# A change to a kernel

A Trainium2 kernel in raw Bass for eight cores. Each change is traced through the code before it is run; then its result is given, and at the end why.

## The inputs

From the reference program:

~~~python
D_MODEL = 1024
BATCH = 8
SEQ = 2048
DEPTH = 2
D_MIX = D_MODEL
HEAD_DIM = 64
D_CONV = D_MIX // 4
D_SGU = D_MIX // 4
SGU_HEADS = D_SGU // HEAD_DIM
D_SB = D_MIX - D_CONV - D_SGU
SB_HEADS = D_SB // HEAD_DIM
D_IN = 2 * D_CONV + 2 * D_SGU + 3 * D_SB
CONV_K = 31
CHUNK = 128
Q_BLOCK = 128
FFN_CONV_K = 3
D_FF = ((8 * D_MODEL // 3 + 127) // 128) * 128
EPS = 1e-6
def setup_inputs(seed: int = 0) -> dict:
    key = jax.random.key(seed)
    ks = jax.random.split(key, 20)
    f32 = jnp.float32
    def nrm(k, shape, scale):
        return jax.random.normal(k, shape, f32) * scale
    return {
        "x": nrm(ks[0], (BATCH, SEQ, D_MODEL), 1.0),
        "g_mix": 1.0 + nrm(ks[1], (DEPTH, D_MODEL), 0.02),
        "w_in": nrm(ks[2], (DEPTH, D_MODEL, D_IN), D_MODEL ** -0.5),
        "conv_w": nrm(ks[3], (DEPTH, CONV_K, D_CONV), CONV_K ** -0.5),
        "conv_b": nrm(ks[4], (DEPTH, D_CONV), 0.02),
        "conv_ln_g": 1.0 + nrm(ks[5], (DEPTH, D_CONV), 0.02),
        "conv_ln_b": nrm(ks[6], (DEPTH, D_CONV), 0.02),
        "sgu_ln_g": 1.0 + nrm(ks[7], (DEPTH, D_SGU), 0.02),
        "sgu_ln_b": nrm(ks[8], (DEPTH, D_SGU), 0.02),
        "sgu_w": nrm(ks[9], (DEPTH, SGU_HEADS, CHUNK, CHUNK), 0.5 * CHUNK ** -0.5),
        "sgu_b": 1.0 + nrm(ks[10], (DEPTH, SGU_HEADS, CHUNK), 0.02),
        "g_out": 1.0 + nrm(ks[11], (DEPTH, D_MIX), 0.02),
        "w_out": nrm(ks[12], (DEPTH, D_MIX, D_MODEL), D_MIX ** -0.5),
        "g_ffn": 1.0 + nrm(ks[13], (DEPTH, D_MODEL), 0.02),
        "w_up": nrm(ks[14], (DEPTH, D_MODEL, 2 * D_FF), D_MODEL ** -0.5),
        "ffn_conv_w": nrm(ks[15], (DEPTH, FFN_CONV_K, 2 * D_FF), FFN_CONV_K ** -0.5),
        "ffn_conv_b": nrm(ks[16], (DEPTH, 2 * D_FF), 0.02),
        "w_down": nrm(ks[17], (DEPTH, D_FF, D_MODEL), D_FF ** -0.5),
        "g_final": 1.0 + nrm(ks[18], (D_MODEL,), 0.02),
    }
~~~

## The kernel

This version passes the check below. Parts that the changes do not touch are left out, as marked.

~~~python
import contextlib
from dataclasses import dataclass
import numpy as np
import ml_dtypes
import concourse.bass as bass
import concourse.mybir as mybir
from concourse.bass_utils import run_bass_kernel_spmd
F32 = mybir.dt.float32
F32R = mybir.dt.float32r
F16 = mybir.dt.float16
BF16 = mybir.dt.bfloat16
AF = mybir.ActivationFunctionType
ALU = mybir.AluOpType
L = 2
S = 2048
D = 1024
DFF = 2816
NQ = 4 * L
EPS = 1e-6
NEG = -30000.0
U_MAX = 2.0 ** 60
PV_CW = 0
PV_CB = 62
PV_LG = 64
PV_LB = 66
PV_GO = 68
PV_GM = 76
PV_GF = 84
PV_GL = 92
PV_FW = 100
PV_FB = 232
PV_SG = 276
PV_SB = 278
NPV = 280
ZB, WB, AVB = 0, 2, 4
DENSE = (5, 6, 7)
NU, NL, NP, NA, NSQ = 4, 3, 2, 2, 3
NG = 4
NTAP = 62
WIN_COLS = ((256, 384, 0, 128), (512, 640, 768, 896), (1536, 1664, 1792, 1920), (2048, 2176, 2304, 2432),
            (1024, 1152, 1280, 1408))
@dataclass
class Slot:
    bank: int
    before: int
    full: int
    after: int
@dataclass
# ... lines 49 to 66 left out
class Plan:
    def __init__(self):
# ... lines 69 to 87 left out
        self.att_in = {}
        self.down = {}
        self.xl_of = {}
        self.late = []
        self.late_bank = None
        self.sum = None
    def flush_sum(self):
        if self.sum:
            self.add("sum", **self.sum)
        self.sum = None
    def flush(self):
        for kind, f in self.late:
            self.steps.append((kind, f))
        self.late = []
        self.late_bank = None
    def add(self, kind, **f):
        self.steps.append((kind, f))
# ... lines 105 to 115 left out
    def spare(self, bank):
        s = Slot(bank, self.free[bank], self.full[bank], self.free[bank] + 1)
        self.free[bank] += 1
        return s
    def hold(self):
        s = self.slot(False)
        self.held.add(s.bank)
        return s
    def take(self, kind, l, col):
        n, r = len(self.jobs), len(self.ring)
        if n in (3, 4):
            self.jobs.append(Job(n, 1, kind, l, col, None, None, True))
            return n
        prev = self.ring[r - 3] if r >= 3 else None
        self.jobs.append(Job(r % 3, r // 3 + 1, kind, l, col, prev, None, n < 3))
        self.ring.append(self.jobs[n])
        return n
    def square(self, kind, first, last, slot, **f):
        self.flush_sum()
        self.add(kind, sq=self.n_sq, **f)
        self.sum = dict(sq=self.n_sq, slot=slot, first=first, last=last)
        self.n_sq += 1
    def rs(self, row, slot, scale, done):
        self.flush_sum()
        self.add("rs", row=row, r=self.n_rs, prev=self.rs_done[row], slot=slot, sq=self.n_sq, scale=scale)
        self.rs_done[row] = done
        self.held.discard(slot.bank)
        self.n_rs += 1
        return self.n_rs
def norm_steps(p, q, which, source, slot=None):
    s = slot or p.hold()
    for m in range(8):
# ... lines 148 to 160 left out
def load_panel(p, q, kind):
    p.add("xload", q=q, what=kind, h=p.n_h, xst=p.n_xst)
    p.n_p1 += 1
    return ("landed", p.n_p1)
def norm_in_steps(p, q, src):
    yield from norm_steps(p, q, "mix", src)
def fin_steps(p):
    for n in range(3):
        yield from norm_steps(p, 4 + n, "fin", ("spare", n), p.spare(ZB + n % 2))
        if n == 0:
            p.add("xfload", q=6, n=2)
        yield
def win_steps(p, q):
# ... lines 174 to 178 left out
    for c in range(5):
        n = p.take("in", l, c)
        for i in range(4):
# ... lines 182 to 192 left out
            yield
def sgu_steps(p, q):
    p.add("sg0", q=q)
    yield
    p.add("sg1", q=q)
    yield
    p.add("sg2", q=q)
    yield
    ms = [p.slot(), p.slot()]
    p.add("sg3", q=q, slots=ms)
    p.add("sg4", q=q, slots=ms)
    yield
    s = p.hold()
    for c in range(2):
        p.square("sg5", c == 0, c == 1, s, q=q, c=c)
    yield
    r = p.rs(1, s, 1.0 / 256, ("ysgu", 2 * (q + 1)))
    yield
    p.add("sg7", q=q, r=r, wout=p.wout.get(q - 1))
    yield
def conv_steps(p, q, parts):
    for i in range(parts):
        p.add("conv", q=q, lo=NTAP * i // parts, hi=NTAP * (i + 1) // parts)
        yield
def conv_tail_steps(p, q):
    p.add("ct0", q=q, slot=p.slot())
    yield
    s = p.hold()
    for c in range(2):
        p.square("ct1", c == 0, c == 1, s, q=q, c=c)
    yield
    r = p.rs(1, s, 1.0 / 256, ("ct", 6 * q + 4))
    yield
    p.add("ct3", q=q, r=r)
    yield
    p.add("ct4", q=q)
    s = p.hold()
    for c in range(2):
        p.square("ct5", c == 0, c == 1, s, q=q, c=c)
    yield
    r = p.rs(1, s, 1.0 / 256, ("yconv", 2 * (q + 1)))
    yield
    p.add("ct6", q=q, r=r, wout=p.wout.get(q - 1))
    yield
def yc_steps(p, q):
    s = p.hold()
    for k in range(4):
        p.square("yc0", k == 0, k == 3, s, q=q, k=k)
    yield
    r = p.rs(1, s, 1.0 / 512, ("yatt", 4 * (q + 1)))
    yield
    p.add("yc2", q=q, r=r, wout=p.wout.get(q - 1))
    yield
# ... lines 246 to 255 left out
def ffn_up_steps(p, q):
    l = q // 4
    p.add("hfix", q=q)
    need = p.n_h
    batch = []
    for gg in range(11):
        n = p.take("up", l, gg)
        for pi in range(2):
            g = 2 * gg + pi
            for which in range(2):
                s = p.slot()
                p.jobs[n].last = s
                p.h_last = s
                p.add("up", q=q, g=g, which=which, pi=pi, job=n, slot=s, need=need, xl=p.n_xl)
                p.flush()
                p.late_bank = s.bank
                p.late = [("taps", dict(q=q, g=g, which=which, slot=s))]
                if which == 1:
                    batch.append(g)
                    if len(batch) == 2:
                        p.late.append(("silu", dict(q=q, gs=tuple(batch))))
                        for b in batch:
                            p.late.append(("mult", dict(q=q, g=b, down=p.down.get(q - 1) if b == 0 else None)))
                        batch = []
                yield 8
    p.flush()
def ffn_down_steps(p, q):
    l = q // 4
    p.down[q] = []
    final = q == NQ - 1
    p.xl_of[q] = []
    store = None
    if not final:
        p.add("xlload", q=q, m=0, n=p.n_xl, xst=q + 1)
    for m in range(8):
        n = p.take("down", l, m)
        s = p.slot()
        p.jobs[n].last = s
        p.down[q].append(s)
        k = p.n_xl
        p.add("down", q=q, m=m, job=n, slot=s, n=k, final=final)
        if not final:
            p.n_xl += 1
            if store is not None:
                p.add("xlstore", **store)
            if m < 7:
                p.add("xlload", q=q, m=m + 1, n=p.n_xl, xst=q + 1)
            store = dict(q=q, m=m, n=k, slot=s)
            p.xl_of[q].append(k)
        yield 22
    if not final:
        p.add("xlstore", **store)
def att_beats(p, q):
    J = q % 4
    tiles = []
    for hp in range(4):
        for kb in range(4 * J + 3, -1, -1):
            tiles.append(Tile(p.n_tile, hp, kb, 128 * max(0, kb - 4 * J), kb == 4 * J + 3, kb == 0, p.n_pair))
            p.n_tile += 1
        p.n_pair += 1
    n = len(tiles)
    need = p.att_in[q]
    def z(i):
        p.add("zu", q=q, t=tiles[i], need=need["kq"] if i == 0 else ())
        p.add("clamp", t=tiles[i])
    z(0)
    p.add("zl", t=tiles[0])
    z(1)
    for i in range(n):
        p.add("w", t=tiles[i])
        if i + 1 < n:
            p.add("zl", t=tiles[i + 1])
        if i + 2 < n:
            z(i + 2)
        p.add("a", t=tiles[i])
        if i:
            p.add("v", q=q, t=tiles[i - 1], need=need["v"] if i == 1 else ())
            if tiles[i - 1].last:
                p.add("ycev", q=q, t=tiles[i - 1])
        yield
    p.add("v", q=q, t=tiles[n - 1], need=())
    p.add("ycev", q=q, t=tiles[n - 1])
    yield
def run(gen):
    for _ in gen:
        pass
def chain(*gens):
    for g in gens:
        yield from g
def due(total, k, n):
    return total * (k + 1) // n - total * k // n
def make_plan():
    p = Plan()
    casts = iter([(0, i) for i in range(5, 26)] + [(1, i) for i in range(26)])
    att = [att_beats(p, q) for q in range(NQ)]
    left = [16 * (q % 4 + 1) + 1 for q in range(NQ)]
    ahead = [round(0.16 * n) if q else 0 for q, n in enumerate(left)]
    n_beat = [0]
    def cast_next(after=None):
        li = next(casts, None)
        if li is not None:
            p.add("cast", l=li[0], i=li[1], after=after)
    def beats(q, n):
        for _ in range(min(n, left[q]) if q < NQ else 0):
            next(att[q])
            left[q] -= 1
            n_beat[0] += 1
            if n_beat[0] % (2 if q == 1 else 3) == 0:
                cast_next()
            if left[q] == 0:
                run(att[q])
    p.add("setup", l=0, slot=p.slot())
    src = load_panel(p, 0, "in")
    run(norm_in_steps(p, 0, src))
    src = load_panel(p, 1, "in")
    p.add("keep")
    conv = conv_steps(p, 0, 31)
    for k, _ in enumerate(win_steps(p, 0)):
        if k >= 7:
            next(conv)
        if k % 4 == 3:
            cast_next(3 if k < 4 else 4 if k < 8 else 5 + k // 4 - 2)
    for q in range(NQ):
        more = q + 1 < NQ
        extra = chain(sgu_steps(p, q), conv, conv_tail_steps(p, q))
        n_extra = 20
        total = left[q]
        if more:
            share_a = round(total * (0.2 if q != 3 else 0))
            share_d = round(total * (0.42 if q != 3 else 0.5))
        else:
            share_a, share_d = 0, round(total * 0.42)
        if q == 0:
            nxt = norm_in_steps(p, 1, src)
            share_a = 5
            for k in range(n_extra):
                next(extra, None)
                if k >= 8:
                    next(nxt, None)
                beats(0, due(total - share_a, k, n_extra))
            run(extra)
            run(nxt)
        else:
            share_u = total - share_a - share_d
            ups = ffn_up_steps(p, q - 1)
            for k in range(44):
                next(ups)
                for _ in range(due(n_extra, k, 44)):
                    next(extra, None)
                if q == 1 and k % 4 == 0:
                    cast_next()
                if k == 4 and more:
                    src = load_panel(p, q + 1, "in")
                beats(q, due(share_u, k, 44))
            run(ups)
            run(extra)
            nxt = norm_in_steps(p, q + 1, src) if more else iter(())
            beats(q, 1)
            for k, _ in enumerate(ffn_down_steps(p, q - 1)):
                for _ in range(2):
                    next(nxt, None)
                beats(q, due(share_d - 1, k, 8))
            run(nxt)
        src = load_panel(p, q, "re")
        yc = yc_steps(p, q)
        conv = iter(())
        if more:
            conv = conv_steps(p, q + 1, 31)
            for k, _ in enumerate(win_steps(p, q + 1)):
                if k >= 7:
                    next(conv)
                if 8 <= k < 15:
                    beats(q, due(share_a, k - 8, 7))
                if k == 7 and q == 3 or k == 14:
                    beats(q, left[q])
                if k > 15:
                    next(yc, None)
                if q == 3 and k == 5:
                    p.add("setup", l=1, slot=p.slot())
                if q == 0 and k in (5, 13):
                    cast_next()
        beats(q, left[q])
        run(yc)
        p.wout[q] = []
        if not more:
            for n in range(2):
                p.add("xfload", q=4 + n, n=n)
        nf = norm_steps(p, q, "ffn", ("wout", p.wout[q]))
        for k, _ in enumerate(wout_steps(p, q)):
            next(conv, None)
            if k:
                next(nf)
                beats(q + 1, due(ahead[q + 1] if more else 0, k, 9))
        next(nf)
        next(conv, None)
        next(nf)
        if more:
            beats(q + 1, due(ahead[q + 1], 8, 9))
        run(nf)
        if more:
            p.add("xst", q=q, slots=p.wout[q])
            p.n_xst += 1
    fin = fin_steps(p)
    for k, _ in enumerate(ffn_up_steps(p, NQ - 1)):
        if k % 15 >= 4:
            next(fin, None)
    for _ in ffn_down_steps(p, NQ - 1):
        next(fin, None)
    run(fin)
    run(norm_steps(p, NQ - 1, "fin", ("down", p.down[NQ - 1])))
    return p
def build():
    nc = bass.Bass("TRN2", target_bir_lowering=False)
    x_d = nc.dram_tensor("x", [4, 128, 8, 512], F32, kind="ExternalInput").ap()
    w_in_d = nc.dram_tensor("w_in", [L, 5, 128, 4096], F32, kind="ExternalInput").ap()
    w_out_d = nc.dram_tensor("w_out", [L, 2, 128, 4096], F32, kind="ExternalInput").ap()
    w_up_d = nc.dram_tensor("w_up", [L, 11, 128, 4096], F32, kind="ExternalInput").ap()
    w_down_d = nc.dram_tensor("w_down", [L, 8, 128, 2816], F32, kind="ExternalInput").ap()
    sgu_w_d = nc.dram_tensor("sgu_w", [L, 128, 4, 128], F32, kind="ExternalInput").ap()
    pvec_d = nc.dram_tensor("pvec", [L, 128, NPV], F32, kind="ExternalInput").ap()
    bs_d = nc.dram_tensor("bs", [L, 128, 2, 128], F32, kind="ExternalInput").ap()
    cb_d = nc.dram_tensor("cbf", [128, 256], BF16, kind="ExternalInput").ap()
    ch_d = nc.dram_tensor("cf16", [128, 256], F16, kind="ExternalInput").ap()
    cf_d = nc.dram_tensor("cf32", [128, 256], F32, kind="ExternalInput").ap()
    out_d = nc.dram_tensor("out", [4, 128, 8, 512], F32, kind="ExternalOutput").ap()
    xs_d = nc.dram_tensor("xs", [4, 128, 8, 512], F32, kind="Internal").ap()
    s_in_d = nc.dram_tensor("s_in", [L, 5, 128, 4096], BF16, kind="Internal").ap()
    s_out_d = nc.dram_tensor("s_out", [L, 2, 128, 4096], BF16, kind="Internal").ap()
    s_up_d = nc.dram_tensor("s_up", [L, 11, 128, 4096], BF16, kind="Internal").ap()
    s_down_d = nc.dram_tensor("s_down", [L, 8, 128, 2816], BF16, kind="Internal").ap()
    def weights(kind, l, i):
        if kind == "in":
            return w_in_d[l, i], s_in_d[l, i], i
        if kind == "out":
            return w_out_d[l, i], s_out_d[l, i], 5 + i
        if kind == "up":
            return w_up_d[l, i], s_up_d[l, i], 7 + i
        return w_down_d[l, i], s_down_d[l, i], 18 + i
    ALL_TILES = [("in", i) for i in range(5)] + [("out", i) for i in range(2)] + [("up", i) for i in range(11)] + [
        ("down", i) for i in range(8)]
    plan = make_plan()
    jobs = plan.jobs
    off = [16512]
    def alloc(name, shape, dt, at=None):
        size = int(np.prod(shape[1:])) * (4 if dt in (F32, F32R) else 2)
        size = (size + 31) // 32 * 32
        o = off[0] if at is None else at
        if at is None:
            off[0] += size
        assert o + size <= 229344, (name, o, size)
        return nc.alloc_sbuf_tensor_at(name, list(shape), dt, offset=o)
    cbf = alloc("cbf_sb", [128, 256], BF16)
    cf16 = alloc("cf16_sb", [128, 256], F16)
# ... lines 509 to 528 left out
    at = [alloc("at%d" % i, [128, 2, 512], BF16) for i in range(NA)]
    gv = [alloc("gv%d" % i, [128, 2, 512], F32) for i in range(NG)]
    halo = alloc("halo", [128, 2, 22, 2], F32)
    hfix = alloc("hfix", [128, 2, 22, 2], F32)
# ... lines 533 to 535 left out
    rs = [alloc("rs%d" % i, [128, 512], F32) for i in range(2)]
    yc = alloc("yc", [128, 4, 512], F32)
    vg_at = off[0]
    vg = alloc("vg", [128, 4, 256], F32)
# ... lines 540 to 547 left out
    triR = cf16[:, 128:256]
    ones32 = cf32[:, 0:128]
    triu = cf32[:, 128:256]
    ps = nc.alloc_psum_tensor("ps", [128, 4096], F32)
    def bank(b):
        return ps[:, 512 * b:512 * b + 512]
    def banks2(b, c0):
        return ps[:, 512 * b:512 * b + 1024].rearrange("p (h c) -> p h c", h=2)[:, :, c0:512]
    def xl(q, n):
        return gv[(22 * q + 18 + n % 2) % NG][:, 0, :]
    def wview(n):
        job = jobs[n]
        if job.kind == "down":
            return wb[job.place][:, 0:2816].rearrange("p (g c) -> p g c", g=22)
        return (wb[job.place][:, :] if job.place < 3 else wa[job.place - 3]).rearrange("p (k c) -> p k c", k=8)
    es = contextlib.ExitStack()
    def sem(name):
        return es.enter_context(nc.semaphore(name))
    with es:
        bank_full = [sem("bank_full%d" % b) for b in range(8)]
        bank_free = [sem("bank_free%d" % b) for b in range(8)]
        w_landed = [sem("w_landed%d" % i) for i in range(3)]
        first_landed = [sem("first_landed%d" % i) for i in range(5)]
        kept = [sem("kept%d" % i) for i in range(5)]
        cast_done = [sem("cast_done%d" % i) for i in range(26)]
        const_landed = [sem("const_landed%d" % i) for i in range(3)]
        pvec_landed = [sem("pvec_landed%d" % i) for i in range(2)]
        par_landed = [sem("par_landed%d" % i) for i in range(2)]
        setup_done = sem("setup_done")
        x_landed = sem("x_landed")
        x_stored = sem("x_stored")
        xl_landed = [sem("xl_landed%d" % i) for i in range(2)]
        xl_stored = [sem("xl_stored%d" % i) for i in range(2)]
        out_stored = sem("out_stored")
        xf_landed = [sem("xf_landed%d" % i) for i in range(3)]
# ... lines 583 to 612 left out
        silu_done = sem("silu_done")
        mul_done = sem("mul_done")
        block = es.enter_context(nc.Block())
        reader = {"h": h_ready, "fin": fin_done, "ct": ct_done, "yconv": yconv_done, "ysgu": ysgu_done,
                  "yatt": yatt_done}
        def wait_drained(eng, slots):
            most = {}
            for s in slots:
                most[s.bank] = max(most.get(s.bank, 0), s.after)
            for b, v in most.items():
                eng.wait_ge(bank_free[b], v)
        def wait_filled(eng, slots):
            most = {}
            for s in slots:
                most[s.bank] = max(most.get(s.bank, 0), s.full)
            for b, v in most.items():
                eng.wait_ge(bank_full[b], v)
        def pv(q, col):
            return pvecs[q // 4][:, col:col + 1]
        @block.tensor
        def _(pe):
            def take(s):
                if s.before:
                    pe.wait_ge(bank_free[s.bank], s.before)
            def weights_in(n):
                job = jobs[n]
                if job.direct:
                    pe.wait_ge(first_landed[job.col], 16)
                else:
                    pe.wait_ge(w_landed[job.place], 16 * (job.fills - 1))
            def setup(f):
                if f["l"] == 0:
                    for i in range(3):
                        pe.wait_ge(const_landed[i], 16)
                s = f["slot"]
                take(s)
                pe.wait_ge(setup_done, (5, 9)[f["l"]])
                for hd in range(4):
                    c, hh = hd // 2, hd % 2
                    ins = pe.matmul(bank(s.bank)[64 * hh:64 * hh + 64, 128 * c:128 * c + 128], lhsT=ones32[:, 0:64],
                                    rhs=wtmp[:, hd, :], start=True, stop=True, skip_group_check=True)
                ins.then_inc(bank_full[s.bank], 1)
            def add_square(f):
                s, n = f["slot"], f["sq"]
                if f["first"]:
                    take(s)
                pe.wait_ge(sq_ready, n + 1)
                pe.matmul(bank(s.bank), lhsT=onesR[:, :], rhs=sqr[n % NSQ][:, :], start=f["first"],
                          stop=f["last"]).then_inc(sq_used, 1)
# ... lines 662 to 686 left out
            def ct0(f):
                s = f["slot"]
                pe.wait_ge(conv_tap, NTAP * (f["q"] + 1))
                take(s)
                for c in range(2):
                    ins = pe.matmul(bank(s.bank), lhsT=ones32, rhs=acc[:, c, :], start=(c == 0), stop=(c == 1))
                ins.then_inc(bank_full[s.bank], 1)
# ... lines 694 to 749 left out
            def wout(f):
# ... lines 751 to 760 left out
                ins.then_inc(bank_full[s.bank], 1)
            def up(f):
                s = f["slot"]
                wv = wview(f["job"])
# ... lines 765 to 775 left out
                ins.then_inc(bank_full[s.bank], 1)
            def down(f):
                s = f["slot"]
                wv = wview(f["job"])
                weights_in(f["job"])
                pe.wait_ge(mul_done, 22 * (f["q"] + 1))
                take(s)
                for g in range(22):
                    ins = pe.matmul(bank(s.bank), lhsT=wv[:, g, :], rhs=actb[:, g, :], start=(g == 0), stop=(g == 21))
                ins.then_inc(bank_full[s.bank], 1)
# ... lines 786 to 791 left out
        def _(act):
            steps = [0]
            def mark(ins):
                ins.then_inc(act_step, 1)
                steps[0] += 1
                return steps[0]
            def setup(f):
                if f["l"] == 0:
                    for i in range(2):
                        act.wait_ge(pvec_landed[i], 16)
            def square_of(src, n):
                if n >= NSQ:
                    act.wait_ge(sq_used, n - NSQ + 1)
                act.activation(out=sqr[n % NSQ][:, :], in_=src, func=AF.Square).then_inc(sq_ready, 1)
            def normsq(f):
                kind, what = f["source"]
# ... lines 808 to 827 left out
            def win(f):
                q, c, i, s = f["q"], f["c"], f["i"], f["slot"]
                J = q % 4
# ... lines 831 to 858 left out
            def ct1(f):
                act.wait_ge(ct_done, 6 * f["q"] + f["c"] + 1)
                square_of(acc[:, f["c"], :], f["sq"])
            def ct4(f):
                q = f["q"]
                act.wait_ge(ct_done, 6 * q + 4)
                for c in range(2):
                    act.activation(out=acc[:, c, :], in_=acc[:, c, :], func=AF.Silu, scale=pv(q, PV_LG + c),
                                   bias=pv(q, PV_LB + c)).then_inc(ct_done, 1)
            def ct5(f):
                act.wait_ge(ct_done, 6 * f["q"] + 5 + f["c"])
                square_of(acc[:, f["c"], :], f["sq"])
            def sg1(f):
                q = f["q"]
                act.wait_ge(var_done, 4 * (q + 1))
                var = sgst[:, 24:32].rearrange("p (j two) -> p j two", two=2)[:, :, 1]
                k = mark(act.activation(out=sgst[:, 32:36], in_=var, func=AF.Ln, bias=EPS))
                act.wait_ge(act_step, k)
                act.activation(out=sgst[:, 32:36], in_=sgst[:, 32:36], func=AF.Exp, scale=-0.5).then_inc(vrs_done, 1)
            def sg5(f):
                act.wait_ge(yb_done, 2 * f["q"] + f["c"] + 1)
                square_of(ug[:, f["c"], :], f["sq"])
            def yc0(f):
                act.wait_ge(yc_done, 4 * f["q"] + f["k"] + 1)
                square_of(yc[:, f["k"], :], f["sq"])
            def zu(f):
                t = f["t"]
                if t.n >= NU:
                    act.wait_ge(a_done, t.n - NU + 1)
                act.wait_ge(z_full, t.n + 1)
                act.activation(out=u[t.n % NU][:, :, t.c0:512], in_=banks2(ZB, t.c0), func=AF.Exp,
                               scale=0.125).then_inc(u_raw, 1)
            def zl(f):
                t = f["t"]
                if t.n >= NL:
                    act.wait_ge(ws_full, t.n - NL + 2)
                act.wait_ge(u_ok, t.n + 1)
                act.activation(out=lt[t.n % NL][:, :, t.c0:512], in_=u[t.n % NU][:, :, t.c0:512], func=AF.Ln,
                               bias=1.0).then_inc(l_done, 1)
            def w(f):
                t = f["t"]
                if t.n >= NP:
                    act.wait_ge(a_done, t.n - NP + 1)
                act.wait_ge(ws_full, t.n + 1)
                act.activation(out=pt[t.n % NP][:, :, t.c0:512], in_=banks2(WB, t.c0), func=AF.Exp,
                               scale=-1.0).then_inc(p_done, 1)
            def ycev(f):
                t, q = f["t"], f["q"]
                act.wait_ge(av_done, t.n + 1)
                if t.hp == 0 and q:
                    act.wait_ge(yatt_done, 4 * q)
                act.activation(out=yc[:, t.hp, :], in_=bank(AVB), func=AF.Copy).then_inc(yc_done, 1)
            def up(f):
                q, g, which, s = f["q"], f["g"], f["which"], f["slot"]
                n = 22 * q + g
                ch = g + 22 * which
                if n >= NG:
                    act.wait_ge(mul_done, n - NG + 1)
                if g == 0 and which == 0:
                    act.wait_ge(hfix_done, q + 1)
                if q and g < 2 and which == 0:
                    act.wait_ge(xl_stored[g], 16 * (f["xl"] // 2))
                act.wait_ge(bank_full[s.bank], s.full)
                act.activation(out=halo[:, which, g, :], in_=bank(s.bank)[:, 510:512],
                               func=AF.Copy).then_inc(t0_done, 1)
                act.activation(out=gv[n % NG][:, which, :], in_=bank(s.bank), func=AF.Identity,
                               scale=pv(q, PV_FW + 3 * ch + 2), bias=pv(q, PV_FB + ch)).then_inc(t0_done, 1)
            def silu(f):
                for g in f["gs"]:
                    n = 22 * f["q"] + g
                    act.wait_ge(tap_done, 5 * n + 5)
                    act.activation(out=gv[n % NG][:, 0, :], in_=gv[n % NG][:, 0, :],
                                   func=AF.Silu).then_inc(silu_done, 1)
            do = {"setup": setup, "normsq": normsq, "rs": rs_row, "win": win, "ct1": ct1, "ct4": ct4, "ct5": ct5, "sg1": sg1,
                  "sg5": sg5, "yc0": yc0, "zu": zu, "zl": zl, "w": w, "ycev": ycev, "up": up, "silu": silu}
            for kind, f in plan.steps:
                if kind in do:
                    do[kind](f)
        @block.vector
        def _(dve):
            steps = [0]
            def mark(ins):
                ins.then_inc(dve_step, 1)
                steps[0] += 1
                return steps[0]
            def setup(f):
                l = f["l"]
                if l == 0:
                    dve.wait_ge(const_landed[2], 16)
                    dve.tensor_copy(out=onesR[:, :], in_=ones32).then_inc(setup_done, 1)
                    for i in range(2):
                        dve.wait_ge(pvec_landed[i], 16)
                        dve.tensor_scalar_mul(out=pvecs[i][:, PV_CW:PV_CW + 62], in0=pvecs[i][:, PV_CW:PV_CW + 62],
                                              scalar1=0.5).then_inc(setup_done, 1)
                for i in range(2):
                    dve.wait_ge(par_landed[i], 16 * (l + 1))
                n = (3, 7)[l]
                dve.tensor_tensor(out=wtmp[:, :, :], in0=wtmp[:, :, :], in1=bass.AP(cf32, 128, [[256, 128], [0, 4], [1, 128]]),
                                  op=ALU.mult).then_inc(setup_done, 1)
                dve.wait_ge(setup_done, n + 1)
                dve.tensor_copy(out=wsT[:, :, :], in_=wtmp[:, :, :]).then_inc(setup_done, 1)
                s = f["slot"]
                dve.wait_ge(bank_full[s.bank], s.full)
                for c in range(2):
                    dve.scalar_tensor_tensor(out=bsb[:, c, :], in0=bank(s.bank)[:, 128 * c:128 * c + 128],
                                             scalar=pvecs[l][:, PV_SB + c:PV_SB + c + 1], in1=bsb[:, c, :],
                                             op0=ALU.mult, op1=ALU.add).then_inc(setup_done, 1)
                dve.wait_ge(setup_done, n + 4)
                dve.engine_nop().then_inc(bank_free[s.bank], 1)
            def hmul(f):
                col = PV_GM if f["which"] == "mix" else PV_GF
                dve.wait_ge(rs_ready, f["r"])
                if f["last"] is not None:
                    dve.wait_ge(bank_full[f["last"].bank], f["last"].full)
                for m in range(8):
                    dve.scalar_tensor_tensor(out=h[:, m, :], in0=xp[:, m, :], scalar=pv(f["q"], col + m),
                                             in1=rs[0][:, :], op0=ALU.mult,
                                             op1=ALU.mult).then_inc(h_ready, 1)
            def finmul(f):
                dve.wait_ge(rs_ready, f["r"])
                kind, what = f["source"]
                buf = xf[what % 2] if kind == "spare" else xp
                for m in range(8):
                    dve.scalar_tensor_tensor(out=buf[:, m, :], in0=buf[:, m, :], scalar=pv(f["q"], PV_GL + m),
                                             in1=rs[0][:, :], op0=ALU.mult,
                                             op1=ALU.mult).then_inc(fin_done, 1)
            rolled = [0]
            def hcroll(f):
                q = f["q"]
                if q:
                    dve.wait_ge(conv_tap, NTAP * q)
                if q % 4 == 0:
                    rolled[0] = mark(dve.memset(hc[:, :, 0:30], 0.0))
                else:
                    rolled[0] = mark(dve.tensor_copy(out=hc[:, :, 0:30], in_=hc[:, :, 512:542]))
            val_slots = [None, None]
            def win(f):
                q, c, i, s = f["q"], f["c"], f["i"], f["slot"]
                J = q % 4
# ... lines 998 to 1004 left out
                elif c == 2:
                    dve.wait_ge(bank_full[s.bank], s.full)
                    dve.tensor_copy(out=kT[:, i, 512 * J:512 * J + 512],
                                    in_=bank(s.bank)).then_inc(bank_free[s.bank], 1)
            def conv(f):
                q = f["q"]
                if f["lo"] == 0:
# ... lines 1012 to 1022 left out
            def ct0(f):
                q, s = f["q"], f["slot"]
                dve.wait_ge(bank_full[s.bank], s.full)
                dve.wait_ge(conv_tap, NTAP * (q + 1))
                for c in range(2):
                    dve.scalar_tensor_tensor(out=acc[:, c, :], in0=bank(s.bank), scalar=-1.0 / 256, in1=acc[:, c, :],
                                             op0=ALU.mult, op1=ALU.add).then_inc(ct_done, 1)
                dve.wait_ge(ct_done, 6 * q + 2)
                dve.engine_nop().then_inc(bank_free[s.bank], 1)
            def ct3(f):
                dve.wait_ge(rs_ready, f["r"])
                for c in range(2):
                    dve.tensor_tensor(out=acc[:, c, :], in0=acc[:, c, :], in1=rs[1][:, :],
                                      op=ALU.mult).then_inc(ct_done, 1)
            def after_wout(f):
                if f["wout"] is not None:
                    wait_filled(dve, f["wout"])
            def ct6(f):
                q, r = f["q"], f["r"]
                after_wout(f)
                dve.wait_ge(ct_done, 6 * (q + 1))
                dve.wait_ge(rs_ready, r)
                for c in range(2):
                    dve.scalar_tensor_tensor(out=yT[:, c, :], in0=acc[:, c, :], scalar=pv(q, PV_GO + c),
                                             in1=rs[1][:, :], op0=ALU.mult, op1=ALU.mult).then_inc(yconv_done, 1)
            def sg0(f):
                q = f["q"]
                dve.wait_ge(gelu_done, q + 1)
                for j in range(4):
                    k = mark(dve.bn_stats(out=sgst[:, 6 * j:6 * j + 6], in_=vg[:, j, :]))
                for j in range(4):
                    dve.wait_ge(dve_step, k - 3 + j)
                    dve.bn_aggr(out=sgst[:, 24 + 2 * j:26 + 2 * j], in_=sgst[:, 6 * j:6 * j + 6]).then_inc(var_done, 1)
            def sg2(f):
                q = f["q"]
                dve.wait_ge(vrs_done, q + 1)
                for j in range(4):
                    dve.tensor_scalar(out=vn[:, j, :], in0=vg[:, j, :], scalar1=sgst[:, 24 + 2 * j:25 + 2 * j],
                                      scalar2=sgst[:, 32 + j:33 + j], op0=ALU.subtract,
                                      op1=ALU.mult).then_inc(vn_done, 1)
# ... lines 1063 to 1078 left out
            def sg7(f):
                q, r = f["q"], f["r"]
                after_wout(f)
                dve.wait_ge(rs_ready, r)
                for c in range(2):
                    dve.scalar_tensor_tensor(out=yT[:, 2 + c, :], in0=ug[:, c, :], scalar=pv(q, PV_GO + 2 + c),
                                             in1=rs[1][:, :], op0=ALU.mult, op1=ALU.mult).then_inc(ysgu_done, 1)
            def yc2(f):
                q, r = f["q"], f["r"]
                after_wout(f)
                dve.wait_ge(rs_ready, r)
                for k in range(4):
                    dve.scalar_tensor_tensor(out=yT[:, 4 + k, :], in0=yc[:, k, :], scalar=pv(q, PV_GO + 4 + k),
                                             in1=rs[1][:, :], op0=ALU.mult, op1=ALU.mult).then_inc(yatt_done, 1)
            def a(f):
                t = f["t"]
                if t.n >= NA:
                    dve.wait_ge(av_done, t.n - NA + 1)
                dve.wait_ge(p_done, t.n + 1)
                dve.tensor_tensor(out=at[t.n % NA][:, :, t.c0:512], in0=u[t.n % NU][:, :, t.c0:512],
                                  in1=pt[t.n % NP][:, :, t.c0:512], op=ALU.mult).then_inc(a_done, 1)
            def wout(f):
                s, m = f["slot"], f["m"]
                dve.wait_ge(x_landed, 16 * f["xre"])
                dve.wait_ge(bank_full[s.bank], s.full)
                dve.tensor_tensor(out=xp[:, m, :], in0=bank(s.bank), in1=xp[:, m, :],
                                  op=ALU.add).then_inc(bank_free[s.bank], 1)
            def hfix_row(f):
# ... lines 1107 to 1110 left out
                if q % 4 == 0:
                    dve.memset(hfix[:, :, :, :], 0.0).then_inc(hfix_done, 1)
                    return
                w = pvecs[q // 4][:, PV_FW:PV_FW + 132].rearrange("p (w g k) -> p w g k", w=2, k=3)
                k = mark(dve.tensor_tensor(out=hfix[:, :, :, 0], in0=halo[:, :, :, 0], in1=w[:, :, :, 0], op=ALU.mult))
# ... lines 1116 to 1120 left out
            def taps(f):
                q, g, which, s = f["q"], f["g"], f["which"], f["slot"]
                n = 22 * q + g
                ch = g + 22 * which
                dst = gv[n % NG]
                dve.wait_ge(t0_done, 2 * (44 * q + 2 * g + which) + 2)
                dve.scalar_tensor_tensor(out=dst[:, which, 1:512], in0=bank(s.bank)[:, 0:511],
                                         scalar=pv(q, PV_FW + 3 * ch + 1), in1=dst[:, which, 1:512], op0=ALU.mult,
                                         op1=ALU.add).then_inc(tap_done, 1)
                dve.wait_ge(tap_done, 5 * n + 2 * which + 1)
                dve.scalar_tensor_tensor(out=dst[:, which, 2:512], in0=bank(s.bank)[:, 0:510],
                                         scalar=pv(q, PV_FW + 3 * ch), in1=dst[:, which, 2:512], op0=ALU.mult,
                                         op1=ALU.add).then_inc(tap_done, 1)
                dve.wait_ge(tap_done, 5 * n + 2 * which + 2)
                if which:
                    if g == 0:
                        dve.wait_ge(hfix_done, q + 1)
                    dve.tensor_tensor(out=dst[:, :, 0:2], in0=dst[:, :, 0:2], in1=hfix[:, :, g, :],
                                      op=ALU.add).then_inc(tap_done, 1)
                dve.engine_nop().then_inc(bank_free[s.bank], 1)
            def down(f):
                s, m, n = f["slot"], f["m"], f["n"]
                dve.wait_ge(bank_full[s.bank], s.full)
                if f["final"]:
                    dst = xp[:, m, :]
                else:
                    dst = xl(f["q"], n)
                    dve.wait_ge(xl_landed[n % 2], 16 * (n // 2 + 1))
                dve.tensor_tensor(out=dst, in0=bank(s.bank), in1=dst, op=ALU.add).then_inc(bank_free[s.bank], 1)
            do = {"setup": setup, "hmul": hmul, "finmul": finmul, "hcroll": hcroll, "win": win, "conv": conv,
                  "ct0": ct0, "ct3": ct3, "ct6": ct6, "sg0": sg0, "sg2": sg2, "sg4": sg4, "sg7": sg7, "yc2": yc2,
                  "a": a, "wout": wout, "hfix": hfix_row, "taps": taps, "down": down}
            for kind, f in plan.steps:
                if kind in do:
                    do[kind](f)
        @block.gpsimd
        def _(pool):
            def cast(l, i):
                src, dst, n = weights(ALL_TILES[i][0], l, ALL_TILES[i][1])
                pool.dma_start(out=dst, in_=src).then_inc(cast_done[n], 16)
            def setup(f):
                if f["l"] == 0:
                    for i in range(5):
                        if i == 1:
                            pool.wait_ge(x_landed, 16)
                        dst = wb[i][:, :] if i < 3 else wa[i - 3]
                        pool.dma_start(out=dst, in_=w_in_d[0, i]).then_inc(first_landed[i], 16)
            def cast_step(f):
                if f["after"] in (3, 4):
                    pool.wait_ge(first_landed[f["after"]], 16)
                elif f["after"] is not None:
                    pool.wait_ge(cast_done[f["after"]], 16)
                cast(f["l"], f["i"])
            def clamp(f):
                t = f["t"]
                pool.wait_ge(u_raw, t.n + 1)
                ap = u[t.n % NU][:, :, t.c0:512]
                pool.tensor_scalar(out=ap, in0=ap, scalar1=U_MAX, scalar2=0.0, op0=ALU.min,
                                   op1=ALU.max).then_inc(u_ok, 1)
            def mult(f):
                n = 22 * f["q"] + f["g"]
                if n == 0:
                    for i in (3, 4):
                        pool.wait_ge(kept[i], 16)
                pool.wait_ge(silu_done, n + 1)
                pool.wait_ge(tap_done, 5 * n + 5)
                if f["down"]:
                    wait_filled(pool, f["down"])
                pool.tensor_tensor(out=actb[:, f["g"], :], in0=gv[n % NG][:, 0, :], in1=gv[n % NG][:, 1, :],
                                   op=ALU.mult).then_inc(mul_done, 1)
            do = {"setup": setup, "cast": cast_step, "clamp": clamp, "mult": mult}
            for kind, f in plan.steps:
                if kind in do:
                    do[kind](f)
        @block.sync
        def _(sp):
            issued = [0]
            def issue_up_to(n):
                while issued[0] <= min(n, len(jobs) - 1):
                    job = jobs[issued[0]]
                    if job.direct:
                        issued[0] += 1
                        continue
                    _, src, i = weights(job.kind, job.l, job.col)
                    if job.prev is not None:
                        sp.wait_ge(bank_full[job.prev.last.bank], job.prev.last.full)
                        if job.prev.direct:
                            sp.wait_ge(kept[job.prev.col], 16)
                    if job.kind == "in" and job.l == 0:
                        sp.wait_ge(kept[i], 16)
                    else:
                        sp.wait_ge(cast_done[i], 16 * (job.l if job.kind == "in" else job.l + 1))
                    cols = 2816 if job.kind == "down" else 4096
                    sp.dma_start(out=wb[job.place][:, 0:cols], in_=src).then_inc(w_landed[job.place], 16)
                    issued[0] += 1
            def setup(f):
                l = f["l"]
                if l == 0:
                    sp.dma_start(out=cf32[:, :], in_=cf_d).then_inc(const_landed[2], 16)
                    sp.dma_start(out=cbf[:, :], in_=cb_d).then_inc(const_landed[0], 16)
                    sp.dma_start(out=cf16[:, :], in_=ch_d).then_inc(const_landed[1], 16)
                    for i in range(2):
                        sp.dma_start(out=pvecs[i][:, :], in_=pvec_d[i]).then_inc(pvec_landed[i], 16)
                else:
                    sp.wait_ge(ysgu_done, 8)
                sp.dma_start(out=wtmp[:, :, :], in_=sgu_w_d[l]).then_inc(par_landed[0], 16)
                sp.dma_start(out=bsb[:, :, :], in_=bs_d[l]).then_inc(par_landed[1], 16)
            def keep(f):
                for i in range(5):
                    sp.wait_ge(first_landed[i], 16)
                    src = wb[i][:, :] if i < 3 else wa[i - 3]
                    sp.dma_start(out=s_in_d[0, i], in_=src).then_inc(kept[i], 16)
            def down_stored(q):
                for i in range(2):
                    last = max(k for k in plan.xl_of[q] if k % 2 == i)
                    sp.wait_ge(xl_stored[i], 16 * (last // 2 + 1))
            def xfload(f):
                q, n = f["q"], f["n"]
                sp.wait_ge(yatt_done, 4 * NQ)
                if n == 2:
                    sp.wait_ge(xf_stored[0], 16)
                down_stored(q)
                sp.dma_start(out=xf[n % 2][:, :, :], in_=xs_d[q % 4]).then_inc(xf_landed[n], 16)
            def xload(f):
# ... lines 1245 to 1249 left out
                if q >= 4:
                    down_stored(q - 4)
                src = x_d[q] if q < 4 else xs_d[q % 4]
                sp.dma_start(out=xp[:, :, :], in_=src).then_inc(x_landed, 16)
            def xst(f):
                wait_drained(sp, f["slots"])
                sp.dma_start(out=xs_d[f["q"] % 4], in_=xp[:, :, :]).then_inc(x_stored, 16)
            def xlload(f):
                n = f["n"]
                sp.wait_ge(x_stored, 16 * f["xst"])
                sp.wait_ge(mul_done, 22 * f["q"] + 20)
                if n >= 2:
                    sp.wait_ge(xl_stored[n % 2], 16 * (n // 2))
                sp.dma_start(out=xl(f["q"], n), in_=xs_d[f["q"] % 4][:, f["m"], :]).then_inc(xl_landed[n % 2], 16)
            def xlstore(f):
                n, s = f["n"], f["slot"]
                sp.wait_ge(bank_free[s.bank], s.after)
                sp.dma_start(out=xs_d[f["q"] % 4][:, f["m"], :], in_=xl(f["q"], n)).then_inc(xl_stored[n % 2], 16)
            def fst(f):
                sp.wait_ge(fin_done, 8 * f["n"])
                kind, what = f["source"]
                if kind == "spare":
                    sp.dma_start(out=out_d[f["q"] % 4], in_=xf[what % 2][:, :, :]).then_inc(xf_stored[what % 2], 16)
                else:
                    sp.dma_start(out=out_d[f["q"] % 4], in_=xp[:, :, :]).then_inc(out_stored, 16)
# ... lines 1275 to 1284 left out
            for i in range(2):
                sp.wait_ge(xl_stored[i], 16 * ((plan.n_xl + 1 - i) // 2))
    return nc
def host_pack(inputs):
    def f(name):
        return np.ascontiguousarray(np.asarray(inputs[name], dtype=np.float32))
    def columns(a, n):
        return a.reshape(n, 128).T
    def tile_of(w, cols):
        k = w.shape[0] // 128
        return w[:, cols].reshape(k, 128, len(cols)).transpose(1, 0, 2).reshape(128, k * len(cols))
    pvec = np.zeros((L, 128, NPV), np.float32)
    w_in, w_out, w_up, w_down = f("w_in"), f("w_out"), f("w_up"), f("w_down")
# ... lines 1298 to 1338 left out
_CACHE = {}
# ... lines 1340 to 1354 left out
~~~

## The check

Each version is built for the chip and then run in the instruction-level simulator with its race detector on. The run must end, and the outputs must be finite and agree with the reference within bounds. A version can fail by a data race, a semaphore race, a deadlock, NaN or inf, wrong values, a read of memory that it has not written, or a refusal by the build. The simulator fills memory that was never written with NaN and refuses most reads of bytes that still belong to an earlier tile.

## Change 1, to the kernel above

~~~diff
--- before.py
+++ after.py
@@ -36,6 +36,8 @@
 DENSE = (5, 6, 7)
 NU, NL, NP, NA, NSQ = 4, 3, 2, 2, 3
 NG = 4
+SHARE = (dict(out=0.2, down=0.0, up=0.6, inp=0.2), dict(out=0.14, down=0.26, up=0.4, inp=0.2),
+         dict(out=0.14, down=0.3, up=0.5, inp=0.06), dict(out=0.14, down=0.3, up=0.56, inp=0.0))
 NTAP = 62
 WIN_COLS = ((256, 384, 0, 128), (512, 640, 768, 896), (1536, 1664, 1792, 1920), (2048, 2176, 2304, 2432),
             (1024, 1152, 1280, 1408))
@@ -349,7 +351,12 @@
     casts = iter([(0, i) for i in range(5, 26)] + [(1, i) for i in range(26)])
     att = [att_beats(p, q) for q in range(NQ)]
     left = [16 * (q % 4 + 1) + 1 for q in range(NQ)]
-    ahead = [round(0.16 * n) if q else 0 for q, n in enumerate(left)]
+    total = list(left)
+    def share(q, stage):
+        if q >= NQ or q == 0:
+            return 5 if q == 0 and stage == "inp" else 0
+        part = SHARE[0 if q == 1 else 3 if q == NQ - 1 else 2 if q == 3 else 1][stage]
+        return round(total[q] * part)
     n_beat = [0]
     def cast_next(after=None):
         li = next(casts, None)
@@ -375,49 +382,49 @@
             next(conv)
         if k % 4 == 3:
             cast_next(3 if k < 4 else 4 if k < 8 else 5 + k // 4 - 2)
+    extra = chain(sgu_steps(p, 0), conv, conv_tail_steps(p, 0))
+    nxt = norm_in_steps(p, 1, src)
+    n_extra = 20
+    for k in range(n_extra):
+        next(extra, None)
+        if k >= 8:
+            next(nxt, None)
+        beats(0, due(total[0] - share(0, "inp"), k, n_extra))
+    run(extra)
+    run(nxt)
     for q in range(NQ):
         more = q + 1 < NQ
-        extra = chain(sgu_steps(p, q), conv, conv_tail_steps(p, q))
-        n_extra = 20
-        total = left[q]
-        if more:
-            share_a = round(total * (0.2 if q != 3 else 0))
-            share_d = round(total * (0.42 if q != 3 else 0.5))
-        else:
-            share_a, share_d = 0, round(total * 0.42)
-        if q == 0:
-            nxt = norm_in_steps(p, 1, src)
-            share_a = 5
-            for k in range(n_extra):
-                next(extra, None)
-                if k >= 8:
-                    next(nxt, None)
-                beats(0, due(total - share_a, k, n_extra))
-            run(extra)
-            run(nxt)
-        else:
-            share_u = total - share_a - share_d
+        yc = yc_steps(p, q)
+        if q:
+            n_up = share(q, "up")
             ups = ffn_up_steps(p, q - 1)
             for k in range(44):
                 next(ups)
-                for _ in range(due(n_extra, k, 44)):
-                    next(extra, None)
-                if q == 1 and k % 4 == 0:
-                    cast_next()
+                if q == 1:
+                    for _ in range(due(n_extra, k, 44)):
+                        next(extra, None)
+                    if k % 4 == 0:
+                        cast_next()
                 if k == 4 and more:
                     src = load_panel(p, q + 1, "in")
-                beats(q, due(share_u, k, 44))
+                    nxt = norm_in_steps(p, q + 1, src)
+                if more and 37 <= k < 42:
+                    next(nxt)
+                    if k > 37:
+                        next(nxt)
+                if more:
+                    beats(q, due(n_up, k, 44))
+                elif k < 38:
+                    beats(q, due(n_up, k, 38))
+                else:
+                    beats(q, left[q])
+                    next(yc, None)
             run(ups)
-            run(extra)
-            nxt = norm_in_steps(p, q + 1, src) if more else iter(())
-            beats(q, 1)
-            for k, _ in enumerate(ffn_down_steps(p, q - 1)):
-                for _ in range(2):
-                    next(nxt, None)
-                beats(q, due(share_d - 1, k, 8))
-            run(nxt)
+            if q == 1:
+                run(extra)
+            if more:
+                run(nxt)
         src = load_panel(p, q, "re")
-        yc = yc_steps(p, q)
         conv = iter(())
         if more:
             conv = conv_steps(p, q + 1, 31)
@@ -425,7 +432,7 @@
                 if k >= 7:
                     next(conv)
                 if 8 <= k < 15:
-                    beats(q, due(share_a, k - 8, 7))
+                    beats(q, due(share(q, "inp"), k - 8, 7))
                 if k == 7 and q == 3 or k == 14:
                     beats(q, left[q])
                 if k > 15:
@@ -445,16 +452,26 @@
             next(conv, None)
             if k:
                 next(nf)
-                beats(q + 1, due(ahead[q + 1] if more else 0, k, 9))
+                beats(q + 1, due(share(q + 1, "out"), k, 9))
         next(nf)
         next(conv, None)
         next(nf)
         if more:
-            beats(q + 1, due(ahead[q + 1], 8, 9))
+            beats(q + 1, due(share(q + 1, "out"), 8, 9))
         run(nf)
         if more:
             p.add("xst", q=q, slots=p.wout[q])
             p.n_xst += 1
+            extra = chain(sgu_steps(p, q + 1), conv, conv_tail_steps(p, q + 1))
+        if q:
+            n_down = share(q + 1, "down")
+            for k, _ in enumerate(ffn_down_steps(p, q - 1)):
+                if more:
+                    for _ in range(due(n_extra, k, 8)):
+                        next(extra, None)
+                    beats(q + 1, due(n_down, k, 8))
+            if more:
+                run(extra)
     fin = fin_steps(p)
     for k, _ in enumerate(ffn_up_steps(p, NQ - 1)):
         if k % 15 >= 4:
@@ -554,7 +571,7 @@
     def banks2(b, c0):
         return ps[:, 512 * b:512 * b + 1024].rearrange("p (h c) -> p h c", h=2)[:, :, c0:512]
     def xl(q, n):
-        return gv[(22 * q + 18 + n % 2) % NG][:, 0, :]
+        return gv[(22 * q + 20 + n % 2) % NG][:, 0, :]
     def wview(n):
         job = jobs[n]
         if job.kind == "down":
@@ -916,8 +933,8 @@
                     act.wait_ge(mul_done, n - NG + 1)
                 if g == 0 and which == 0:
                     act.wait_ge(hfix_done, q + 1)
-                if q and g < 2 and which == 0:
-                    act.wait_ge(xl_stored[g], 16 * (f["xl"] // 2))
+                if q and 2 <= g < 4 and which == 0:
+                    act.wait_ge(xl_stored[g - 2], 16 * (f["xl"] // 2))
                 act.wait_ge(bank_full[s.bank], s.full)
                 act.activation(out=halo[:, which, g, :], in_=bank(s.bank)[:, 510:512],
                                func=AF.Copy).then_inc(t0_done, 1)
@@ -1257,7 +1274,7 @@
             def xlload(f):
                 n = f["n"]
                 sp.wait_ge(x_stored, 16 * f["xst"])
-                sp.wait_ge(mul_done, 22 * f["q"] + 20)
+                sp.wait_ge(mul_done, 22 * f["q"] + 22)
                 if n >= 2:
                     sp.wait_ge(xl_stored[n % 2], 16 * (n // 2))
                 sp.dma_start(out=xl(f["q"], n), in_=xs_d[f["q"] % 4][:, f["m"], :]).then_inc(xl_landed[n % 2], 16)
~~~

### Trace

1. Hunks in order.
   - SHARE: attention shares only.
   - `total`, `share`: replace `ahead`.
   - Loop body: `extra` and the norm for panel 0 move ahead of the loop. The norm `nxt` now starts inside `ffn_up_steps(p, q - 1)`. `ffn_down_steps(p, q - 1)` leaves its place after up. `yc` starts early for the last panel.
   - `share(q, "inp")` in the win loop.
   - Tail: `extra` for q+1 is rebuilt after `xst`, then down(q-1) runs. Touched: gv, xp, h, actb, DENSE banks, x_stored, xl_*.
   - `xl`: 18 becomes 20.
   - `up` on act: `g < 2` becomes `2 <= g < 4`, with `xl_stored[g - 2]`.
   - `xlload`: mul_done 22q+20 becomes 22q+22.

2. New order of steps. Iteration q: up(q-1), norm mix(q+1), load "re" q, win(q+1), yc(q), wout(q), ffn norm q, xst(q), down(q-1) with extra(q+1). After the loop come up(7) and down(7). Every up(q) still follows down(q-1), so `p.down.get(q - 1)` holds eight slots when read, and `n_xl` is 8q there.

3. Does an xl DMA overwrite gv while a mult still reads it? For q'=0, xl uses slots 20%4=0 and 21%4=1, last used by groups 20 and 21. `mul_done, 22*q+22` covers all 22 mults, so group 21 is included. For q'=1: 42%4=2 and 43%4=3, groups 42 and 43, wait 44. For q'=6: 152%4=0 and 153%4=1, wait 154. Each mult waited for silu_done and tap_done, so the act and DVE writes precede. The DMA is ordered.

4. Does the next up overwrite a slot still being stored? up(1) groups 0, 1 have n=22, 23: slots 2, 3, not xl(0) slots. They need mul_done 19 and 20, as printed. Groups 2, 3 have n=24, 25: slots 0, 1, the xl slots for even and odd n. They wait `xl_stored[0]` and `[1]` for 16*(8//2)=64, four stores each. up(7): n=156, 157, slots 0, 1, `n_xl`=56, wait 448: 28 stores of each parity. `which == 1` writes the other half later on the same in-order act queue. The parity matches because each down starts at a multiple of 8.

5. Is x_stored ambiguous, since xst(q) is now issued before xlload(q-1) waits `16 * f["xst"]`? That xst is q, the stores of panels 0..q-1. The Trainium skill's DMA page warns that two DMAs in flight on one semaphore can satisfy a count early. Store q is 16 more. `load_panel(p, q, "re")` carries `xst=p.n_xst`, equal to q, and xload must overwrite xp, the source of store q-1. Its wait lines are left out, so the number is not visible. A wait of 16q there means store q-1 had landed before store q was issued, and the later wait is already met. For q=7 no xst(7) is added.

6. DRAM panels. down(q-1) touches `xs_d[(q-1)%4]`, xst(q) touches `xs_d[q%4]`: different panels. Load of panel 4 (iteration 3) calls `down_stored(0)`; down(0) is in iteration 1, earlier on SP. `xfload` q=4, 5 sits in iteration 7 before wout; down(4) and down(5) are in iterations 5 and 6. `xfload` q=6 is in fin, after down(6) in iteration 7. No SP wait points at a later SP step.

7. xf is now loaded before down(6) runs. Does xf cover something that down(6) uses? The allocation lines are left out. up(7) and down(7) already ran beside fin with the same actb, gv and wb, so those must be disjoint from xf for any version to be right; down(6) adds no other buffer.

8. h: `nxt` starts at k=37 while up(q-1) still reads h until k=43. Trips: k=37 one next, k=38..41 two each, nine in all. If the ninth emitted hmul, up steps 42 and 43 would read the wrong panel. norm_steps is partly left out; it loops over m in 0..7. The wout loop pairs seven nexts at k=1..7 with m=0..6, then an eighth for m=7, a ninth between, and `run(nf)` later. Eight squares and one rs fit; hmul then falls to `run(nxt)` after `run(ups)`, with `p.h_last` the last up slot, whose full count hmul waits for. The printed lines point to no conflict.

9. xp: the "in" load at k=4 is unchanged; the "re" load still follows `run(nxt)`, so the `h=p.n_h` it carries includes the mix multiply.

10. Banks at q=1: extra and nxt now overlap. extra has 7 sgu steps, about 9 conv steps (31 minus 13 in win, 9 in wout) and 7 tail steps. ct1 takes its hold at k=39 and rs frees it at k=41; nxt holds from k=37 to about 41. Two of banks 5, 6, 7 are held, leaving one for up. Does one bank deadlock? PE up(i+1) needs taps(i); taps(i) needs only act up(i), which is earlier. Act up(i+1) then follows PE. If taps(i) is still deferred, no DVE step depending on a later PE step may precede it: beats could supply such an `a`. `late_bank` exists for that meeting, but slot is left out. extra already holds banks inside up in the original, so that guard is needed there too.
    sg3, which needs two slots, falls early (k below 10), before nxt holds. In later panels it runs in the down loop with no other hold; DVE `down` drains each bank in its own step.

11. yT, vg, ug, acc: sgu(q+1) follows win(q+1) and precedes win(q+2) as before. sg7, ct6 and yc2 keep `after_wout` with `p.wout.get(q)`, now complete. rs row 1 goes yc(q), then extra(q+1), in plan order; row 0 goes mix rs, hmul, then ffn. setup l=1 waits `ysgu_done, 8`; sgu(3) is in iteration 2. bsb and wsT are safe.

12. actb: up(q) mult g=0 waits for all eight down(q-1) slots to fill; pool order covers the other groups. PE down waits `mul_done, 22*(q+1)`.

13. Casts: five in win(0), five in the 17 beats of panel 0, two in win(1): tiles 5..16 issued before wout(0), then more beats. up(0) needs 7..17, and up's own loop adds eleven. down now comes later. The pool stream does not starve SP.

14. Attention: at q=3 share inp is 0.06*65, about 4, but `k == 7 and q == 3` runs the remaining beats before k=8, ahead of the kT writes of c=2. At q=7, k=38 runs `left[q]`, then yc starts after the last ycev. `share(8, ...)` is 0.

15. Forecast: no printed line shows a fault. The riskiest new access is the xl DMA into gv and its reuse, closed by `mul_done, 22 * f["q"] + 22` and `xl_stored[g - 2]`. Residual doubt lies in the left-out slot and norm_steps lines with two banks held at q=1. A pass is expected.

Verdict before the run: it passes the check (chance of passing: 82 in 100).

### Result

The version failed with a semaphore race.

~~~text
SemaphoreRace: SP (I-26071) waits for semaphore $147 cast_done18 >= 16, which can be met by Pool (I-24776) (incremented it to 16) and also by Pool (I-24924) (incremented it to 32): on hardware the wait may pass after either.
~~~

## Trying a fix

The message says that SP's wait `cast_done18 >= 16` can be met by Pool's DMA that brings the semaphore to 16 or by the one that brings it to 32. Tile 18 is "down" column 0: the first increment is cast (0, 18), the second cast (1, 18), and `cast` issues both with no wait between them. Counting `cast_next` calls in the changed plan: 5 in win(0), 5 in panel 0's beats, 2 in win(1), 4 beside wout(0), 11 plus 10 in up(0), 3 in win(2). The fortieth is cast (1, 18), at k = 14 of win(2). Moving `ffn_down_steps(p, q - 1)` behind wout(1) set this off: its first job reuses the place of win(2)'s last job, so SP waits only after that. Casts 19 to 22, at least, have the same slip. The repair must order the layer 1 cast after the counted increment. A Pool wait in `cast` does so for every tile cast twice, 5 to 25, without tying Pool to SP's progress.

~~~diff
--- before.py
+++ after.py
@@ -1175,4 +1175,6 @@
             def cast(l, i):
                 src, dst, n = weights(ALL_TILES[i][0], l, ALL_TILES[i][1])
+                if l and n >= 5:
+                    pool.wait_ge(cast_done[n], 16)
                 pool.dma_start(out=dst, in_=src).then_inc(cast_done[n], 16)
             def setup(f):
~~~

Cast (1, n) is now issued only after cast (0, n) has landed, so an increment to 32 follows the counted 16 whenever SP waits. Tiles 0 to 4 are excluded because only layer 1 raises their semaphores; a wait there would never end. The new wait needs only an earlier Pool DMA, 26 casts back, so it cannot close a cycle. The remaining risk is a second fault of the moved down stage that this race hid, in the left-out bank or load lines. Chance of passing: 80 in 100.

The patched version passed the check.

The run confirms the patch in the simulator; the patched version was not run on a chip. It cures the fault, and holds Pool's later clamps and mults until the layer 0 cast has landed. Corrections: "no wait between them" is false, since `clamp` and `mult` wait, though not on `cast_done18`. With wout_steps guessed at eight yields, six beats remain for win(2), so cast (1, 18) is issued at k = 13, not 14. "The repair must" is too strong: ordering after SP's wait would also do.

## Why change 1 failed

The rule that decides the case concerns a wait for at least a count. An increment that the wait did not count is safe when it is ordered after the wait, or after the increments that were counted. It races when it is ordered after neither and the wait can also be met by it in place of one that was counted.

Before the change the plan gave the first of these. `ffn_down_steps(p, q - 1)` stood straight after up(q-1), so SP's first layer 0 waits for the down tiles, those of down(0), came ahead of win(2), and the layer 1 casts of those tiles came later. No wait in `cast` stated that order.

On a chip the DMA page's hazard is early completions of a second DMA filling the count for a first. Both casts are Pool DMAs, and that page says nothing orders DMAs across the 16 engines. An early pass would need layer 1 shares to finish while layer 0's are outstanding, many casts later: unlikely, but not excluded by a wait.

The trace in hindsight. Step 13 looked at the right semaphore and asked only whether "The pool stream does not starve SP". It assumed that early casts are harmless. The opposite question, whether layer 1's cast of the same tile can be issued before layer 0's wait, was not put. The same step noted that "down now comes later", which is what brings the two together. It named "up(0) needs 7..17" and stopped there: the down tiles, 18 onward, got no count.

Step 5 tested this kind of ambiguity on `x_stored` and did not carry it to `cast_done`. Step 1's list of what the move touches leaves `cast_done` out. Step 1 also calls the norm that moves ahead of the loop panel 0's; the diff moves `norm_in_steps(p, 1, src)`, which is panel 1's. That slip has no part in the fault.

Step 15's "no printed line shows a fault" is false: the cast list, `cast` and SP's wait are all printed. The fault was not in the xl DMA, which it called the riskiest access. Steps 3 and 4, which order that DMA and its reuse, hold, and the patched version keeps their lines.

To carry over. When a change moves a consumer later while its producer stream keeps its pace, check every counted semaphore that the producer increments again for a later use: the second increment must be ordered after the wait for the first count, or after the first increment itself.
